# A change to a kernel

A Trainium2 kernel in raw Bass. Each change is traced through the code before it is run; then its result is given, and at the end why.

## The inputs

From the reference program:

~~~python
D_MODEL = 1024
BATCH = 1
SEQ = 1024
DEPTH = 1
DEC_BATCH = 8
DEC_SEQ = 1
PAST_LEN = 1024
PAGE_SIZE = 128
HEAD_DIM = 64
NSA_HEADS = 8
CMP_BLOCK = 32
SEL_BLOCK = 64
TOP_N = 16
WINDOW = 512
DIFF_HEADS = 4
DIFF_KV_HEADS = 2
DIFF_GROUP = DIFF_HEADS // DIFF_KV_HEADS
DIFF_VDIM = 2 * HEAD_DIM
NSA_WIDTH = NSA_HEADS * HEAD_DIM
DIFF_WIDTH = DIFF_HEADS * DIFF_VDIM
D_FF = ((8 * D_MODEL + 3 * 256 - 1) // (3 * 256)) * 256
Q_BLOCK = 128
CACHE_SIZES = (HEAD_DIM, HEAD_DIM, HEAD_DIM, HEAD_DIM, DIFF_KV_HEADS * 2 * HEAD_DIM, DIFF_KV_HEADS * DIFF_VDIM)
CACHE_W = sum(CACHE_SIZES)
WIN_W = 2 * HEAD_DIM
IN_SIZES = (NSA_WIDTH, CACHE_W, WIN_W, 3 * NSA_HEADS, DIFF_HEADS * 2 * HEAD_DIM, 2 * D_MODEL)
IN_W = sum(IN_SIZES)
FORCE_SCORE = 1e9
NEG_INF = -1e30
EPS = 1e-6
kernel_name = 'nsa_diffattn_gated_merge_step'
~~~

The reference program's inputs, by name, type and shape:

~~~text
x_prompt: float32 [1, 1024, 1024]
x_sample: float32 [8, 1, 1024]
cache_kv: float32 [1, 80, 128, 768]
state_win_kv: float32 [1, 8, 512, 128]
page_table: int32 [8, 8]
c_prompt: float32 [1, 1024]
c_sample: float32 [8, 1024]
w_ada: float32 [1, 1024, 6144]
b_ada: float32 [1, 6144]
norm1_g: float32 [1, 1024]
norm2_g: float32 [1, 1024]
w_in: float32 [1, 1024, 3992]
nsa_q_norm: float32 [1, 64]
nsa_k_norm: float32 [1, 3, 64]
nsa_cmp_wk: float32 [1, 32]
nsa_cmp_wv: float32 [1, 32]
nsa_cmp_pe: float32 [1, 32, 64]
diff_q_norm: float32 [1, 64]
diff_k_norm: float32 [1, 64]
diff_lambda: float32 [1, 4, 64]
diff_subln: float32 [1, 128]
w_br_nsa: float32 [1, 512, 1024]
w_br_diff: float32 [1, 512, 1024]
w_out: float32 [1, 1024, 1024]
w_ffn_in: float32 [1, 1024, 5632]
w_ffn_out: float32 [1, 2816, 1024]
~~~

## The kernel

This version passes the check below. Parts that the changes do not touch are left out, as marked.

~~~python
from contextlib import ExitStack
import numpy as np
from collections import namedtuple
import concourse.bass as bass
from concourse import mybir
F32 = mybir.dt.float32
F32R = mybir.dt.float32r
I32 = mybir.dt.int32
ALU = mybir.AluOpType
ACT = mybir.ActivationFunctionType
AX = mybir.AxisListType
ds = bass.ds
P = 128
D = 1024
KD = D // P
SEQ = 1024
TT = SEQ // P
# ... lines 18 to 27 left out
D_FF = 2816
# ... lines 29 to 37 left out
MC = 2 * D
TCH = NTOK // 3
assert ZCH * NZCH == ZW and TCH * 3 == NTOK
class Scope:
# ... lines 42 to 48 left out
            for x in Scope.cleared:
                self.nc.release_semaphore(x)
            for x in self.sems:
                self.nc.gpsimd.sem_clear(x)
            Scope.cleared = self.sems
        return self.stack.__exit__(*a)
    def sb(self, name, shape, dt=F32, side=None):
        return self.stack.enter_context(self.nc.sbuf_tensor(f"{self.tag}_{name}", shape, dt, side=side or self.side))
    def ps(self, name, shape, dt=F32):
        return self.stack.enter_context(self.nc.psum_tensor(f"{self.tag}_{name}", shape, dt))
    def sem(self, name):
        self.sems.append(self.nc.alloc_semaphore(f"{self.tag}_{name}"))
        return self.sems[-1]
    def pool_sem(self, name):
        return self.nc.alloc_semaphore(f"{self.tag}_{name}")
def f32(ap):
    return ap.bitcast(F32)
def modulation_and_h(nc, io, g):
    WC = 256
    NMOD = 6 * D // WC
    ZC = ZW // 8
# ... lines 70 to 76 stand in the diff
        whi = [s.sb(f"whi{i}", [P, KD, WC], F32R) for i in range(SPLITS)]
        wlo = [s.sb(f"wlo{i}", [P, KD, WC], F32R) for i in range(SPLITS)]
        c9 = s.sb("c9", [NC9, D])
        c18 = s.sb("c18", [P, KD, 2 * NC9], F32R)
        pick = s.sb("pick", [2 * NC9, NC9])
        mod = [s.sb(f"mod{i}", [2 * NC9, WC]) for i in range(2)]
        x = s.sb("x", [P, TT, D])
        xs = c9[0:NDEC, :]
        ssq = s.sb("ssq", [P, TT + 1])
        rstd = s.sb("rstd", [P, TT + 1])
        rows64 = s.sb("rows64", [64, P])
        biasT = s.sb("biasT", [P, 6 * KD])
        hf = s.sb("hf", [P, 3, 512])
        junk = hf[:].rearrange("p a b -> p (a b)")[:, 0:D]
        aT = s.sb("aT", [P, KD, NC9])
        hs = s.sb("hs", [P, KD, NDEC])
        pc = s.ps("pc", [P, KD, NC9])
        pm = [s.ps(f"pm{i}", [2 * NC9, WC]) for i in range(3)]
        pt = [s.ps(f"pt{i}", [P, 512]) for i in range(3)]
        pq = s.ps("pq", [P, 2, NC9])
        c_in, rows_in, w_in = s.sem("c_in"), s.sem("rows_in"), [s.sem(f"w_in{i}") for i in range(RAWS)]
        x_in, xs_in = [s.pool_sem(f"x_in{t}") for t in range(TT)], s.pool_sem("xs_in")
# ... lines 99 to 104 left out
        w_all = io["w_in"][0].rearrange("(k p) n -> p k n", p=P)
# ... lines 106 to 108 left out
        with nc.Block() as block:
            @block.sync
            def _(sp):
# ... lines 112 to 116 left out
                for p, (kind, n) in enumerate(SEQUENCE):
                    if p >= RAWS:
                        old, k = SEQUENCE[p - RAWS]
# ... lines 120 to 123 left out
                    if kind == "w":
                        sp.dma_start(wr[p % RAWS][:], w_ada[:, :, n * WC:(n + 1) * WC]).then_inc(w_in[p % RAWS], 16)
                    else:
                        sp.dma_start(wr[p % RAWS][:, :, 0:ZC], w_all[:, :, n * ZC:(n + 1) * ZC]).then_inc(w_in[p % RAWS], 16)
                load_constants(sp, io, g)
                sp.dma_start(g.graw0[:], w_all[:, :, C_M:C_M + P]).then_inc(g.graw_in, 16)
            def loaded(engine, m):
                engine.wait_ge(w_in[m % RAWS], m // RAWS * 16 + 16)
            @block.gpsimd
            def _(pool):
                pool.wait_ge(w_in[1], 16)
# ... lines 135 to 139 left out
            def _(act):
# ... lines 141 to 159 left out
                for p, (kind, n) in enumerate(SEQUENCE):
                    if kind == "w":
# ... lines 162 to 164 left out
                        act.activation(whi[n % SPLITS][:], wr[p % RAWS][:], ACT.Copy).then_inc(w_hi, 1)
# ... lines 166 to 174 left out
            def _(pe):
# ... lines 176 to 185 left out
                def mod_transposed(m):
                    pe.wait_ge(pm_read, place["w", m] + 1)
                    if m:
                        pe.wait_ge(modT_sb, m)
                    for q in range(2):
                        mm = pe.matmul(pq[:, q, :], mod[m % 2][:, q * P:(q + 1) * P], pick[:], start=True, stop=True)
                    mm.then_inc(modT_ps, 1)
# ... lines 193 to 200 left out
                        mm.then_inc(h_ps, 1)
                for p, (kind, n) in enumerate(SEQUENCE):
                    if p >= 3:
                        pe.wait_ge(pm_read, p - 2)
                    if kind == "w":
                        pe.wait_ge(w_lo, n + 1)
                        for k in range(KD):
                            for q, b in enumerate((whi, wlo)):
                                mm = pe.matmul(pm[p % 3][:], c18[:, k, :], b[n % SPLITS][:, k, :], start=(k == 0 and q == 0), stop=(k == KD - 1 and q == 1))
                    else:
                        loaded(pe, p)
                        pe.wait_ge(coef, 3)
                        for k in range(KD):
                            mm = pe.matmul(pm[p % 3][0:NDEC, 0:ZC], hs[:, k, :], wr[p % RAWS][:, k, 0:ZC], start=(k == 0), stop=(k == KD - 1))
                    mm.then_inc(pm_full, 1)
                    if p and SEQUENCE[p - 1][0] == "w":
                        mod_transposed(SEQUENCE[p - 1][1])
                    if p == UNIT0 - 1:
                        pe.wait_ge(xn_done, 1)
                        for k in range(KD):
                            mm = pe.transpose(pc[:, k, 0:NDEC], xs[:, k * P:(k + 1) * P], g.ident[0:NDEC, 0:NDEC])
                        mm.then_inc(hs_ps, 1)
                    turned(unit_at(p))
                mod_transposed(NMOD - 1)
            @block.vector
            def _(dve):
                dve.memset(ssq[:], 0.0).then_inc(ss0, 1)
                dve.wait_ge(g.const_ready, 2)
                dve.tensor_tensor(pick[:], g.ident[0:2 * NC9, 0:NC9], g.ident[0:2 * NC9, NC9:2 * NC9], ALU.add).then_inc(picked, 1)
                dve.wait_ge(cT_ps, 1)
                dve.tensor_copy(c18[:, :, 0:NC9], pc[:]).then_inc(cT_done, 1)
                dve.wait_ge(cT_done, 1)
                dve.tensor_tensor(c18[:, :, NC9:2 * NC9], pc[:], f32(c18[:, :, 0:NC9]), ALU.subtract).then_inc(cT_done, 1)
                dve.wait_ge(r_ps, 1)
                dve.tensor_copy(g.gT[:], pt[0][:, 0:16]).then_inc(r_done, 1)
                dve.tensor_copy(biasT[:], pt[0][:, 16:64]).then_inc(r_done, 1)
                dve.wait_ge(r_done, 2)
                def read(p):
                    kind, n = SEQUENCE[p]
                    dve.wait_ge(pm_full, p + 1)
                    if kind == "w":
                        if n >= 2:
                            dve.wait_ge(modT_ps, n - 1)
                        dve.tensor_copy(mod[n % 2][:], pm[p % 3][:]).then_inc(pm_read, 1)
                    else:
                        dve.tensor_copy(g.zd[:, n * ZC:(n + 1) * ZC], pm[p % 3][0:NDEC, 0:ZC]).then_inc(pm_read, 1)
                def mod_biased(m):
                    dve.wait_ge(modT_ps, m + 1)
                    dve.tensor_tensor(g.modT[:, 2 * m:2 * m + 2, :], pq[:], biasT[:, 2 * m:2 * m + 2].unsqueeze(2).broadcast_to([P, 2, NC9]),
                                      ALU.add).then_inc(modT_sb, 1)
# ... lines 251 to 270 left out
                for p, (kind, n) in enumerate(SEQUENCE):
                    if kind == "w":
                        dve.wait_ge(w_hi, n + 1)
                        dve.tensor_tensor(wlo[n % SPLITS][:], wr[p % RAWS][:], f32(whi[n % SPLITS][:]), ALU.subtract).then_inc(w_lo, 1)
                    if p >= 1:
                        read(p - 1)
                    if p >= 2 and SEQUENCE[p - 2][0] == "w":
                        mod_biased(SEQUENCE[p - 2][1])
                    if p == RATE + 1:
                        dve.wait_ge(modT_sb, RATE)
                        dve.scalar_tensor_tensor(out=aT[:], in0=g.modT[:, KD:2 * KD, :], scalar=1.0,
                                                 in1=g.gT[:, 0:KD].unsqueeze(2).broadcast_to([P, KD, NC9]), op0=ALU.add, op1=ALU.mult).then_inc(coef, 1)
                        dve.wait_ge(sq_done, TT + 1)
                        dve.tensor_scalar(rstd[:], ssq[:], 1.0 / D, EPS, ALU.mult, ALU.add).then_inc(rstd_done, 1)
                        dve.wait_ge(std_done, 1)
                        dve.reciprocal(rstd[:], rstd[:]).then_inc(rstd_done, 1)
                        dve.wait_ge(rstd_done, 2)
                        dve.tensor_scalar(xs, xs, rstd[0:NDEC, TT:TT + 1], None, ALU.mult).then_inc(xn_done, 1)
                    if RATE + 1 <= p <= RATE + 4:
                        for t in range(2 * (p - RATE - 1), 2 * (p - RATE)):
                            normalised(t)
                    high_h(unit_at(p, 3))
                    if p == UNIT0:
                        decode_h()
                read(len(SEQUENCE) - 1)
                for m in range(NMOD - 2, NMOD):
                    mod_biased(m)
Z_AHEAD = 4
Z_ORDER = [4, 5, 0, 1, 2, 3]
def project_token_major(nc, io, g, a):
    NM6 = ZW // ZCH
    ORDER = Z_ORDER
    g.tsel = a.sb("tsel", [P, SEQ])
    g.twin = a.sb("twin", [P, WINDOW + P])
    g.tcmp = a.sb("tcmp", [P, TT * 32])
    g.seen = a.sb("seen", [P, TT * 32])
    g.rs = a.sb("rs", [P, TT, NG])
    rs = g.rs
    with Scope(nc, "z") as s:
        raw, hi0, lo0 = g.zraw[:], g.zhi[:], g.zlo[:]
        whi = [hi0, s.sb("whi1", [P, KD, ZCH], F32R)[:]]
        wlo = [lo0, s.sb("wlo1", [P, KD, ZCH], F32R)[:]]
        sq = [s.sb(f"sq{i}", [P, 8 * HD]) for i in range(2)]
        iot = s.sb("iot", [P, SEQ], I32)
        acc = g.z_banks + [s.ps(f"acc{i}", [P, 512]) for i in range(2)]
        w_in, raw_free, w_hi, w_lo = s.sem("w_in"), s.sem("raw_free"), s.sem("w_hi"), s.sem("w_lo")
        acc_full, z_done = s.sem("acc_full"), s.sem("z_done")
        sqd, ssd, means, roots, chain, rs_q, gat = (s.sem(x) for x in ("sqd", "ssd", "means", "roots", "chain", "rs_q", "gat"))
        iota, tabs, keeps, qp = s.sem("iota"), s.sem("tabs"), s.sem("keeps"), s.sem("qp")
        w = io["w_in"][0].rearrange("(k p) n -> p k n", p=P)
        closing = {1: ((C_QD, 8, 14),), 3: ((C_QN, NH, 0),), 5: ((C_SK, 1, 8), (C_DK, 4, 9), (C_WK, 1, 13))}
        units = [(n, t) for n in range(NM6) for t in range(TT)]
        turns = {u: i for i, u in enumerate((n, t) for n, t in units if n in closing)}
        with nc.Block() as block:
            @block.sync
            def _(sp):
                for n, c in enumerate(ORDER):
                    if n >= 2:
                        sp.wait_ge(raw_free, n - 1)
                        sp.dma_start(raw, w[:, :, c * ZCH:(c + 1) * ZCH]).then_inc(w_in, 16)
# ... lines 331 to 366 left out
            def _(act):
                for u, (n, t) in enumerate(units):
                    c = ORDER[n]
                    act.wait_ge(acc_full, u + 1)
                    act.activation(g.z[:, t, c * ZCH:(c + 1) * ZCH], acc[u % 6][:, 0:ZCH], ACT.Copy).then_inc(z_done, 1)
# ... lines 372 to 387 left out
            def _(dve):
# ... lines 389 to 393 left out
                def split(n):
                    j = n % 2
                    if n >= 2:
                        dve.wait_ge(w_in, n * 16 - 16)
# ... lines 398 to 459 left out
def prepare_keys(nc, io, g, a):
# ... lines 461 to 465 left out
    with Scope(nc, "keys") as s:
# ... lines 467 to 479 left out
        with nc.Block() as block:
            @block.scalar
            def _(act):
# ... lines 483 to 486 left out
                for i in range(6):
                    own = upper[i % 2]
                    act.wait_ge(kt, i // 2 + 1)
                    act.activation(g.kk[i][own, :], pk[i // 2 % 2][own, :], ACT.Copy).then_inc(khi, 1)
# ... lines 491 to 599 left out
def attention(nc, io, g):
    items, jobs = attention_stream()
    NU = 2 * TT
# ... lines 603 to 621 left out
    start, earlier, at_bank, holder = [], [], 0, [None] * BANKS
# ... lines 623 to 633 left out
    with Scope(nc, "nsa") as s:
# ... lines 635 to 673 left out
        with nc.Block() as block:
# ... lines 675 to 813 left out
            def _(act):
                def evacuate(t):
# ... lines 816 to 819 left out
                    act.activation(probT[t % 2][:, 0:n, :].rearrange("p a b -> p (a b)"), tp[0][:, 0:n * P],
                                   ACT.Copy).then_inc(tp_act, 1)
                def finish_two(t):
# ... lines 823 to 825 left out
                    act.activation(g.z[:, i, j * 2 * HD + C_QD:(j + 1) * 2 * HD + C_QD], o, ACT.Copy, scale=share2[:, i, 0:1]).then_inc(d_step, 1)
# ... lines 827 to 839 left out
                for n, (kind, x) in enumerate(items):
                    if kind == "queries":
                        h, half = x
                        act.wait_ge(q_ps, 2 * h + half + 1)
                        act.activation(qhi[h % 2][:, half * HALF:(half + 1) * HALF], sc[:, start[n]:start[n] + HALF], ACT.Copy).then_inc(q_hi, 1)
                    if kind == "two queries":
                        y, half = x
                        act.wait_ge(q2_ps, 2 * y + half + 1)
                        act.activation(q2hi[y % 2][:, half * HALF:(half + 1) * HALF], sc[:, start[n]:start[n] + HALF], ACT.Copy).then_inc(q2_hi, 1)
# ... lines 849 to 873 left out
            def _(dve):
# ... lines 875 to 887 left out
                def shares_of_two(t):
                    jb = jobs[t]
                    f, i, at, gate = jb.at // 4, jobs[t].tile, jb.at % NU - 3, jb.head * 3 + 1
# ... lines 891 to 897 left out
                    dve.tensor_tensor(r, r, g.G[:, low:high + 1:high - low, gate:gate + 2], ALU.mult).then_inc(shares, 1)
# ... lines 899 to 1029 left out
def tail(nc, io, g):
    KB = NH * HD // P
    NU = 4 * KB + 1
    NF = D_FF // P
    NO = 3 * KD
    LASTP = SEQ - 2 * TCH
    with Scope(nc, "tail") as s:
        pair = lambda a: a.rearrange("p (i k n) -> p i k n", i=2, n=P)
        raw, whi, wlo = pair(g.br_raw[:]), pair(g.br_hi[:]), pair(g.br_lo[:])
        raw, whi, wlo = ([a[:, i] for i in range(2)] for a in (raw, whi, wlo))
        gate = [a[:].rearrange("p (b t) -> p b t", b=2) for a in g.gates]
        flat = lambda a: a.rearrange("p k t -> p (k t)")
        chunk = [g.wo0[:]] + [g.wo14[:, i * 2048:(i + 1) * 2048] for i in range(4)] + [g.wo57[:, i * 2048:(i + 1) * 2048] for i in range(3)]
        wo_hi = [a[:, 0:1024].rearrange("p (k n) -> p k n", k=KD) for a in chunk]
        wo_lo = [a[:, 1024:2048].rearrange("p (k n) -> p k n", k=KD) for a in chunk]
        wo_raw = [g.raw1[:, i * KD:(i + 1) * KD, :] for i in range(2)]
        x2T = g.x2T[:]
        slots = [g.x_slots[:, i * D:(i + 1) * D] for i in range(4)] + [g.gates[1][:, i * D:(i + 1) * D] for i in range(2)]
        xt = [slots[t] if t < 6 else slots[t - 6] for t in range(TT)]
        xst = slots[2][0:NDEC, :]
        temp = [g.gates[0][:, i * TCH:(i + 1) * TCH] for i in range(6)]
        sq, part, rstd, t_n = temp[0:2], temp[2:4], temp[4], [temp[5], g.t1[:]]
        raw_u = [g.gates[1][:, 0:2 * D].rearrange("p (k n) -> p k n", k=2 * KD), g.raw1[:]]
        uhi = [g.uhi0[:], chunk[0].rearrange("p (k n) -> p k n", k=2 * KD)]
        ulo = [g.ulo0[:], chunk[1].rearrange("p (k n) -> p k n", k=2 * KD)]
        raw_o = [g.raw_o[:, i * D:(i + 1) * D] for i in range(2)]
        ohi, olo = [chunk[3 + i][:, 0:D] for i in range(2)], [chunk[3 + i][:, D:2 * D] for i in range(2)]
        a_hi = [g.wo57[:, 2 * i * NTOK:(2 * i + 1) * NTOK] for i in range(2)]
# ... lines 1058 to 1064 stand in the diff
        b_br = [bank[:, i, :] for i in range(6)]
        b_turn = [bank[:, i, :] for i in range(2, 8)]
        b_out = [bank[:, i, :] for i in (6, 7, 0, 1)]
        b_x = [bank[:, i, :] for i in (2, 3)]
# ... lines 1069 to 1075 stand in the diff
        wo_in, wo_hi_done, wo_split = [s.sem(f"wo_in{i}") for i in range(2)], s.sem("wo_hi_done"), s.sem("wo_split")
        x_in = [s.pool_sem(f"tail_x_in{t}") for t in range(TT + 1)]
        xT_ps, xT_sb, out_full, comb, d8_done = (s.sem(x) for x in ("xT_ps", "xT_sb", "out_full", "comb", "d8_done"))
        sq_done, added, ss_ps, mean, root, rs = (s.sem(x) for x in ("sq_done", "added", "ss_ps", "mean", "root", "rs"))
        t_done, h_hi_done, h_ready, hs_st, coef = (s.sem(x) for x in ("t_done", "h_hi_done", "h_ready", "hs_st", "coef"))
        u_in, o_in = [s.sem(f"u_in{i}") for i in range(2)], [s.sem(f"o_in{i}") for i in range(2)]
        raw_u_free, raw_o_free, u_hi_done, u_ready, o_hi_done, o_ready = (
            s.sem(x) for x in ("raw_u_free", "raw_o_free", "u_hi_done", "u_ready", "o_hi_done", "o_ready"))
        gate_full, val_full, silu_done, a_done, a_hi_done, a_ready = (
            s.sem(x) for x in ("gate_full", "val_full", "silu_done", "a_done", "a_hi_done", "a_ready"))
        o_full, o_read, tot0, fin_s, y_ps = (s.sem(x) for x in ("o_full", "o_read", "tot0", "fin_s", "y_ps"))
        y_sb, y_out = [s.sem(f"y_sb{i}") for i in range(2)], [s.sem(f"y_out{i}") for i in range(4)]
        w_a = io["w_br_nsa"][0].rearrange("(k p) n -> p k n", p=P)
        w_b = io["w_br_diff"][0].rearrange("(k p) n -> p k n", p=P)
        w_out = io["w_out"][0].rearrange("(k p) n -> p k n", p=P)
        gate_v = io["gate_d"].rearrange("(b r) t -> r b t", b=2)
        x_v = io["x_prompt"][0].rearrange("(t p) d -> p t d", p=P)
        w_u = io["w_ffn_in"][0].rearrange("(k p) n -> p k n", p=P)
        w_o = io["w_ffn_out"][0]
        y_v = io["y_p"][0].rearrange("(t p) d -> p t d", p=P)
        cols = [C_QN + k * P for k in range(KB)] + [C_QD + k * P for k in range(KB)]
        tok = lambda c: slice(c * TCH, (c + 1) * TCH)
        rows = lambda t: P if t < TT else NDEC
        part_w = lambda c: TCH if c < 2 else LASTP
        comb_at = lambda u: u + 1 if u < 2 * KD else 2 * (u + 1) - 2 * KD
        MERGED = KD + 2
        NORM_AT = {3: (0, 1, 2), 4: (3, 4, 5), 5: (6, 7)}
        BR_ALL = 6 * KD
        def oT(u):
            if u < NU - 1:
                half = slice(u // KD * 512, u // KD * 512 + 512)
                return b_turn[u % 6], g.oT_hi[:, u % KD, half], g.oT_lo[:, u % KD, half]
            return (b_turn[u % 6][:, 0:2 * KB * NDEC].rearrange("p (k t) -> p k t", k=2 * KB), g.oT_hi[:, :, SEQ:NTOK],
                    g.oT_lo[:, :, SEQ:NTOK])
        def channel(a, n):
            return a[:, n, :] if isinstance(n, int) else a[:, ds(n, 1), :].rearrange("p a t -> p (a t)")
        with nc.Block() as block:
            @block.sync
            def _(sp):
                with sp.Fori(0, KD // 2) as i:
                    for j in range(2):
                        n = i * 2 + j
# ... lines 1118 to 1123 stand in the diff
                    sp.dma_start(wo_raw[n % 2], w_out[:, :, n * P:(n + 1) * P]).then_inc(wo_in[n % 2], 16)
                with sp.Fori(0, NF // 2) as i:
                    for j in range(2):
                        f = i * 2 + j
                        sp.wait_ge(raw_u_free, f + 1)
                        sp.dma_start(raw_u[j][:, 0:KD, :], w_u[:, :, ds(f * P, P)]).then_inc(u_in[j], 16)
                        sp.dma_start(raw_u[j][:, KD:2 * KD, :], w_u[:, :, ds(f * P + D_FF, P)]).then_inc(u_in[j], 16)
                        sp.wait_ge(raw_o_free, f + 1)
                        sp.dma_start(raw_o[j], w_o[ds(f * P, P), :]).then_inc(o_in[j], 16)
                for t in range(TT + 1):
# ... lines 1134 to 1149 stand in the diff
                for t in range(4, 6):
                    pool.dma_start(xt[t], x_v[:, t, :]).then_inc(x_in[t], 16)
                for t in range(6, 8):
                    pool.wait_ge(xT_sb, 2 * (t - 6) + 2)
                    pool.dma_start(xt[t], x_v[:, t, :]).then_inc(x_in[t], 16)
                pool.wait_ge(xT_sb, 6)
                pool.dma_start(xst, io["x_sample"].rearrange("b t d -> (b t) d")).then_inc(x_in[TT], 16)
            def act_merge(act):
                def hi_branch(n, j, round):
                    act.wait_ge(w_in[j], round * 32 + 32)
                    act.wait_ge(w_free, n + 1)
                    act.activation(whi[j], raw[j], ACT.Copy).then_inc(w_hi, 1)
                def hi_merged(n, j):
                    act.wait_ge(merged, n + 1)
                    act.activation(channel(m_hi, n), gate[j][:, 0, :], ACT.Copy).then_inc(m_hi_done, 1)
                for u in range(NU):
                    act.wait_ge(oT_ps, u + 1)
                    act.activation(oT(u)[1], oT(u)[0], ACT.Copy).then_inc(oT_hi_done, 1)
                    if u == 3:
                        hi_branch(0, 0, 0)
                act.wait_ge(oT_split, NU)
                hi_branch(1, 1, 0)
                with act.Fori(0, KD // 2 - 1) as i:
# ... lines 1173 to 1176 left out
            def act_output(act):
                def hi_output_weights(n):
                    act.wait_ge(wo_in[n % 2], n // 2 * 16 + 16)
                    act.activation(wo_hi[n], wo_raw[n % 2], ACT.Copy).then_inc(wo_hi_done, 1)
                def x_evacuated(v):
                    t, half = v // 2, v % 2
                    act.wait_ge(xT_ps, v + 1)
                    if v < 2 * TT:
                        act.activation(x2T[:, half * 4:half * 4 + 4, t * P:(t + 1) * P], b_x[v % 2].rearrange("p (k t) -> p k t", k=4),
                                       ACT.Copy).then_inc(xT_sb, 1)
                    else:
                        act.activation(x2T[:, :, SEQ:NTOK], b_x[v % 2][:, 0:KD * NDEC].rearrange("p (k t) -> p k t", k=KD),
                                       ACT.Copy).then_inc(xT_sb, 1)
# ... lines 1190 to 1236 left out
            def hi_hidden(act, f, j):
                act.wait_ge(u_in[j], (f - j) * 16 + 32)
                act.activation(uhi[j], raw_u[j], ACT.Copy).then_inc(u_hi_done, 1)
            def silu(act, f, j, c):
# ... lines 1241 to 1243 left out
                act.activation(sg[(j + c) % 2], pg[(j + c) % 2][:, 0:TCH], ACT.Silu).then_inc(silu_done, 1)
            def act_ffn(act):
                def hi_output(f, j):
                    act.wait_ge(o_in[j], (f - j) * 8 + 16)
                    act.activation(ohi[j], raw_o[j], ACT.Copy).then_inc(o_hi_done, 1)
                def silus(f, j):
                    silu(act, f, j, 0)
                    hi_output(f, j)
                    for c in range(1, 3):
                        silu(act, f, j, c)
                hi_output(0, 0)
                for c in range(1, 3):
                    silu(act, 0, 0, c)
                with act.Fori(0, NF // 2 - 1) as i:
                    for j in range(2):
                        f = i * 2 + j
                        act.wait_ge(val_full, f * 3 + 3)
                        hi_hidden(act, f + 2, j)
                        silus(f + 1, 1 - j)
                silus(NF - 1, 1)
# ... lines 1264 to 1272 stand in the diff
                act_output(act)
                act_ffn(act)
            def pe_merge(pe):
                def turned(u):
                    if u >= 6:
                        pe.wait_ge(oT_split, u - 5)
                    if u < NU - 1:
                        col = cols[u % KD]
                        for q in range(4):
                            mm = pe.transpose(b_turn[u % 6][:, q * P:(q + 1) * P], g.z[:, u // KD * 4 + q, col:col + P], g.ident[:])
                    else:
                        for k in range(2 * KB):
                            mm = pe.transpose(b_turn[u % 6][:, k * NDEC:(k + 1) * NDEC], g.zdo[:, k * P:(k + 1) * P],
                                              g.ident[0:NDEC, 0:NDEC])
                    mm.then_inc(oT_ps, 1)
                def branch(j, c, b):
                    for k in range(b * KB, (b + 1) * KB):
                        for q, (w, o) in enumerate(((whi, g.oT_hi), (wlo, g.oT_hi), (whi, g.oT_lo))):
                            mm = pe.matmul(b_br[c * 2 + b][:, 0:TCH], w[j][:, k, :], o[:, k, tok(c)],
                                           start=(k == b * KB and q == 0), stop=(k == (b + 1) * KB - 1 and q == 2))
# ... lines 1293 to 1313 left out
                with pe.Fori(0, KD // 2 - 1) as i:
# ... lines 1315 to 1325 left out
            def pe_output(pe):
# ... lines 1327 to 1342 left out
                for u in range(3 * KD):
                    c, n = u // KD, u % KD
                    if n == 0:
                        pe.wait_ge(m_split, KD + c)
# ... lines 1347 to 1364 left out
            def hidden(pe, f, j, before=None):
                pe.wait_ge(u_ready, f + 1)
                for c in range(3):
# ... lines 1368 to 1372 left out
                    for v, (banks, full) in enumerate(((pg, gate_full), (pv, val_full))):
# ... lines 1374 to 1380 left out
                        if before is not None:
                            output(pe, before, 1 - j, 2 * c + v)
            def output(pe, f, j, p):
                if p == 0:
                    pe.wait_ge(o_ready, f + 1)
                c = p // 2
                pe.wait_ge(a_ready, f * 3 + c + 1)
                for k in range(p % 2 * 4, p % 2 * 4 + 4):
                    u = c * KD + k
                    pe.wait_ge(o_read, f * NO + u + 1)
                    for q, (a, w) in enumerate(((a_hi, ohi), (a_hi, olo), (a_lo, ohi))):
                        mm = pe.matmul(po[u % 4][:, 0:TCH], w[j][:, k * P:(k + 1) * P], a[j][:, tok(c)], start=(q == 0), stop=(q == 2))
                    mm.then_inc(o_full, 1)
            def pe_ffn(pe):
                def back(t):
                    c = (t * P + P - 1) // TCH
                    if t < TT:
                        pe.wait_ge(o_read, (NF - 1) * NO + (c + 1) * KD + 4)
                    else:
                        pe.wait_ge(fin_s, 2)
                    for half, banks in enumerate((pg, pv)):
                        if t >= 2:
                            pe.wait_ge(y_sb[half], t - 1)
                        for q in range(4):
                            mm = pe.transpose(banks[t % 2][0:rows(t), q * P:(q + 1) * P], x2T[:, half * 4 + q, t * P:t * P + rows(t)], g.ident[:])
                        mm.then_inc(y_ps, 1)
                hidden(pe, 0, 0)
                with pe.Fori(0, NF // 2 - 1) as i:
                    hidden(pe, i * 2 + 1, 1, before=i * 2)
                    hidden(pe, i * 2 + 2, 0, before=i * 2 + 1)
                hidden(pe, NF - 1, 1, before=NF - 2)
                for p in range(4):
                    output(pe, NF - 1, 1, p)
# ... lines 1414 to 1422 stand in the diff
                pe_merge(pe)
                pe_output(pe)
                pe_ffn(pe)
            def dve_merge(dve):
                def lo_branch(n, j):
                    dve.wait_ge(w_hi, n + 1)
                    dve.tensor_tensor(wlo[j], raw[j], f32(whi[j]), ALU.subtract).then_inc(w_lo, 1)
                    dve.wait_ge(w_lo, n + 1)
                    dve.sem_inc(raw_free, 1)
                def gated_product(n, j, c, b):
                    dve.wait_ge(br_full, n * 6 + c * 2 + b + 1)
                    gt = gate[j][:, b, tok(c)]
                    dve.tensor_tensor(gt, b_br[c * 2 + b][:, 0:TCH], gt, ALU.mult).then_inc(prod, 1)
                def merge(n, j, round):
                    lo_branch(n + 1, 1 - j)
                    dve.wait_ge(gate_in[j], round * 16 + 16)
                    for c in range(3):
                        for b in range(2):
                            gated_product(n, j, c, b)
                    dve.sem_inc(w_free, 1)
                    dve.wait_ge(prod, n * 6 + 12)
                    dve.tensor_tensor(gate[j][:, 0, :], gate[j][:, 0, :], gate[j][:, 1, :], ALU.add).then_inc(merged, 1)
                    dve.wait_ge(m_hi_done, n + 1)
                    dve.tensor_tensor(channel(m_lo, n), gate[j][:, 0, :], f32(channel(m_hi, n)), ALU.subtract).then_inc(m_split, 1)
                    dve.wait_ge(m_split, n + 1)
                    dve.sem_inc(gate_free, 1)
                def merge_last(n, j):
                    dve.wait_ge(gate_in[j], n // 2 * 16 + 16)
                    for c in range(3):
# ... lines 1452 to 1454 left out
                        both, first, second = m_hi[:, n, tok(c)], gate[j][:, 0, tok(c)], gate[j][:, 1, tok(c)]
# ... lines 1456 to 1459 left out
                        dve.tensor_tensor(m_lo[:, n, tok(c)], first, f32(both), ALU.subtract).then_inc(m_split, 1)
# ... lines 1461 to 1463 left out
                dve.sem_inc(gate_free, 2)
# ... lines 1465 to 1476 left out
                with dve.Fori(0, KD // 2 - 1) as i:
# ... lines 1478 to 1484 left out
            def split_hidden(dve, f, j):
                dve.wait_ge(u_hi_done, f + 1)
                dve.tensor_tensor(ulo[j], raw_u[j], f32(uhi[j]), ALU.subtract).then_inc(u_ready, 1)
                dve.wait_ge(u_ready, f + 1)
                dve.sem_inc(raw_u_free, 1)
            def activated(dve, f, j, c):
# ... lines 1491 to 1493 left out
                dve.tensor_tensor(av[b], pv[b][:, 0:TCH], sg[b], ALU.mult).then_inc(a_done, 1)
            def dve_output(dve):
# ... lines 1496 to 1514 left out
                def rooted(c):
# ... lines 1516 to 1518 left out
                    dve.tensor_scalar(rstd, b_ss, 1.0 / D, EPS, ALU.mult, ALU.add).then_inc(mean, 1)
# ... lines 1520 to 1593 left out
            def dve_ffn(dve):
                def split_output(f, j):
                    dve.wait_ge(o_hi_done, f + 1)
                    dve.tensor_tensor(olo[j], raw_o[j], f32(ohi[j]), ALU.subtract).then_inc(o_ready, 1)
                    dve.wait_ge(o_ready, f + 1)
                    dve.sem_inc(raw_o_free, 1)
                def gated(f, j, before=None):
                    for c in range(3):
                        n = f * 3 + c
                        if before is not None:
                            accumulate(before, 2 * c)
# ... lines 1605 to 1611 left out
                        if before is not None:
                            accumulate(before, 2 * c + 1)
                        if c == 1:
                            split_output(f, j)
                def accumulate(f, p):
                    c = p // 2
                    for k in range(p % 2 * 4, p % 2 * 4 + 4):
                        u = c * KD + k
                        here = x2T[:, k, c * TCH:c * TCH + part_w(c)]
                        dve.wait_ge(o_full, f * NO + u + 1)
                        mm = dve.scalar_tensor_tensor(out=here, in0=po[u % 4][:, 0:part_w(c)], scalar=g.modT[:, 5 * KD + k, NDEC:NC9], in1=here,
                                                      op0=ALU.mult, op1=ALU.add)
                        if c < 2:
                            mm.then_inc(o_read, 1)
                    if c == 2:
                        four = total_s[:, p % 2 * 4:p % 2 * 4 + 4, :]
                        dve.tensor_tensor(four, four, bank[:, 4:8, LASTP:TCH], ALU.add).then_inc(o_read, 4)
                dve.wait_ge(tot0, 1)
                gated(0, 0)
                with dve.Fori(0, NF // 2 - 1) as i:
                    for j in range(2):
                        f = i * 2 + j
                        dve.wait_ge(val_full, f * 3 + 3)
                        split_hidden(dve, f + 2, j)
                        gated(f + 1, 1 - j, before=f)
                gated(NF - 1, 1, before=NF - 2)
                for p in range(4):
# ... lines 1639 to 1657 stand in the diff
                dve_merge(dve)
                dve_output(dve)
                dve_ffn(dve)
def load_constants(act, io, g):
    gains = [io["nsa_q_norm"][0:1, :]] + [io["nsa_k_norm"][0, i:i + 1, :] for i in range(3)] + \
        [io["diff_k_norm"][0:1, :], io["diff_q_norm"][0:1, :]]
    for i, gn in enumerate(gains):
        act.dma_start(g.gain[:, i, :], gn.broadcast_to([P, HD])).then_inc(g.loads, 16)
    act.dma_start(g.subln[:], io["diff_subln"][0:1, :].broadcast_to([P, 2 * HD])).then_inc(g.loads, 16)
    act.dma_start(g.lamb[:].rearrange("p a b -> p (a b)"),
                  io["diff_lambda"].rearrange("l a b -> l (a b)").broadcast_to([P, 4 * HD])).then_inc(g.loads, 16)
    for q in range(4):
        quarter = slice(32 * q, 32 * q + 32)
        act.dma_start(g.pe4[quarter, :], io["nsa_cmp_pe"][0]).then_inc(g.loads, 16)
        act.dma_start(g.wcol[quarter, 0:1], io["nsa_cmp_wk"].rearrange("l c -> c l")).then_inc(g.loads, 16)
        act.dma_start(g.wcol[quarter, 1:2], io["nsa_cmp_wv"].rearrange("l c -> c l")).then_inc(g.loads, 16)
def gates_and_decode(nc, io, g):
    NM = MC // P
    NP = NDEC // 2
    R = 16
    NW = WINDOW // P
# ... lines 1679 to 1684 left out
    with Scope(nc, "dec") as s:
# ... lines 1686 to 1688 left out
        gate = [s.sb(f"gate{i}", [P, TCH]) for i in range(3)]
# ... lines 1690 to 1751 left out
        w_in = [s.pool_sem(f"w_in{i}") for i in range(2)]
# ... lines 1753 to 1766 left out
        nm_done, nmT_ps, diag_done, mb_ps, shifted, exps, sums, pv, o_done = (
            s.sem(x) for x in ("nm_done", "nmT_ps", "diag_done", "mb_ps", "shifted", "exps", "sums", "pv", "o_done"))
        o_out, od_in = s.pool_sem("o_out"), s.sem("od_in")
        z_in, z_hi, z_lo, z_early = s.sem("z_in"), s.sem("z_hi"), s.sem("z_lo"), s.sem("z_early")
        w = io["w_in"][0].rearrange("(k p) n -> p k n", p=P)
# ... lines 1772 to 1774 left out
        with nc.Block() as block:
            @block.sync
            def _(sp):
# ... lines 1778 to 1783 left out
                for p in range(NP):
                    pages = []
                    for x in range(2):
# ... lines 1787 to 1791 left out
                        for pg in range(NPAGE):
                            n = (2 * p + x) * NPAGE + pg
                            page = sp.value_load(ptab[0:1, n:n + 1], min_val=0, max_val=io["cache_kv"].shape[1] - 1)
                            sp.dma_start(kin[:, x, pg, :], io["cache_kv"][0, ds(page, 1), :, 0:KW].rearrange("a p c -> (a p) c")
# ... lines 1796 to 1798 left out
                    if p >= 2:
                        sp.wait_ge(pv, 2 * (p - 1))
                    for x in range(2):
                        rows = io["state_win_kv"][0, 2 * p + x].rearrange("(t p) c -> p t c", p=P)
                        sp.dma_start(kwin[:, :, x, :], rows[:, :, 0:HD]).then_inc(wk_in, 16)
                        sp.dma_start(wval[p % 2][:, :, x, :], rows[:, :, HD:2 * HD]).then_inc(wv_in[p % 2], 16)
                    if p:
                        sp.wait_ge(pv, 2 * p)
# ... lines 1807 to 1814 left out
                    for x in range(2):
                        for pg in range(NPAGE):
                            n = (2 * p + x) * NPAGE + pg
                            page = sp.value_load(ptab[0:1, n:n + 1], min_val=0, max_val=io["cache_kv"].shape[1] - 1)
                            sp.dma_start(vin[:, x, pg, :], io["cache_kv"][0, ds(page, 1), :, KW:CACHE_W].rearrange("a p c -> (a p) c")
# ... lines 1820 to 1833 left out
            def _(pool):
                def load_weights(n):
                    if n >= 2:
                        pool.wait_ge(raw_free, n - 1)
                    pool.dma_start(raw[n % 2][:], w[:, :, C_M + n * P:C_M + (n + 1) * P]).then_inc(w_in[n % 2], 16)
# ... lines 1839 to 1867 left out
                flat = wcw[:].rearrange("p t n -> p (t n)")
                for v in range(2):
                    for j in range(4):
                        o = v * 32 + j
                        pool.tensor_copy(flat[:, o:o + 68 * (NPAGE - 1) + 1:68], g.wcmp[:, v, 28 + j:29 + j].broadcast_to([P, NPAGE])).then_inc(cst, 1)
# ... lines 1873 to 1881 left out
                for H in range(HALVES):
                    if H % 6 == 1 and H // 6 + 2 < NM:
                        load_weights(H // 6 + 2)
                    for p in range(NP):
                        h = H - OFF - STEP * p
                        if h == 0:
# ... lines 1888 to 1894 left out
                            if p:
                                pool.wait_ge(pv, 2 * p - 1)
# ... lines 1897 to 1906 left out
            def _(act):
# ... lines 1908 to 1913 left out
                def gates(G):
# ... lines 1915 to 1918 left out
                    act.activation(gate[c][:], gacc[G % 2][:, 0:TCH], ACT.Sigmoid).then_inc(acc_free, 1)
                    act.wait_ge(acc_free, G + 1)
                    act.dma_start(io["gate_d"][n * P:(n + 1) * P, c * TCH:(c + 1) * TCH], gate[c][:]).then_inc(gate_out[c], 16)
# ... lines 1922 to 1929 left out
                for H in range(HALVES):
                    if H % 2 == 0 and H:
                        gates(H // 2 - 1)
                    for p in range(NP):
# ... lines 1934 to 1941 left out
                        if 1 <= h < 1 + NY:
# ... lines 1943 to 1946 left out
                            act.activation(kT[at % 3][:], kt[at % 2][:], ACT.Copy).then_inc(kt_sb, 1)
# ... lines 1948 to 1966 left out
            def _(pe):
# ... lines 1968 to 2052 left out
                def values(p, part):
                    new = lambda at: sco[0:1, at:at + R]
                    if part == 0:
# ... lines 2056 to 2061 left out
                        mm.then_inc(pv, 1)
# ... lines 2063 to 2071 left out
                    else:
# ... lines 2073 to 2076 left out
                        if part == 3:
                            pe.matmul(odf[0:R, :], new(S_DIF + NPAGE * R), vnew[:, 256:768], start=False, stop=True).then_inc(pv, 1)
# ... lines 2079 to 2138 left out
            def _(dve):
# ... lines 2140 to 2144 left out
                def split(n):
# ... lines 2146 to 2148 left out
                    else:
                        dve.wait_ge(w_in[j], (n + 1) // 2 * 16)
# ... lines 2151 to 2311 left out
                def outputs(p):
                    dve.wait_ge(pv, 2 * p + 2)
# ... lines 2314 to 2411 left out
def trunk_step(nc, io):
    g = Globals()
    Scope.cleared = []
    with Scope(nc, "g") as s:
# ... lines 2416 to 2462 left out
        with Scope(nc, "late") as late:
# ... lines 2464 to 2467 left out
            g.gates = [late.sb(f"gate{i}", [P, 2 * NTOK]) for i in range(2)]
# ... lines 2469 to 2474 left out
            with Scope(nc, "l1") as o:
                g.x_slots = o.sb("x_slots", [P, 4 * D])
# ... lines 2477 to 2485 left out
            with Scope(nc, "l3") as o:
                o.sb("to_raw_o", [P, 4 * D + KD * NTOK + 2 * D])
                g.raw_o = o.sb("raw_o", [P, 2 * D])
                o.sb("to_act", [P, KD * NTOK - 4 * D + 4 * NTOK])
                g.act = o.sb("act", [P, 4 * TCH])
            tail(nc, io, g)
_OUTS = [("y_p", (1, SEQ, D)), ("y_s", (NDEC, 1, D)), ("kv_p", (1, 1, SEQ, CACHE_W)),
         ("kv_s", (1, NDEC, 1, CACHE_W)), ("win_p", (1, 1, WINDOW, 128)), ("win_s", (1, NDEC, WINDOW, 128))]
_SCRATCH = [("mod_d", (NC9, 6 * D)), ("gate_d", (MC, NTOK)), ("x2_d", (SEQ, D)), ("x2s_d", (NDEC, D)), ("new_d", (NDEC, C_G - C_CK)), ("dec_d", (NDEC * 8, 5 * HD))]
# ... lines 2495 to 2513 left out
~~~

## The check

Each version is built for the chip and then run in the instruction-level simulator with its race detector on. The run must end, and the outputs must be finite and agree with the reference within bounds. A version can fail by a data race, a semaphore race, a deadlock, NaN or inf, wrong values, a read of memory that it has not written, or a refusal by the build. The simulator fills memory that was never written with NaN and refuses most reads of bytes that still belong to an earlier tile.

## Change 1, to the kernel above

~~~diff
--- before.py
+++ after.py
@@ -70,7 +70,7 @@
     NZ = ZW // ZC
     RAWS, SPLITS = 3, 3
     RATE, UNIT0 = 8, 12
-    SEQUENCE = [("w", m) for m in range(12)] + [x for i in range(NZ) for x in (("w", 12 + i), ("z", i))] + [("w", m) for m in range(12 + NZ, NMOD)]
+    SEQUENCE = [("w", m) for m in range(NMOD)] + [("z", i) for i in range(NZ)]
     place = {x: p for p, x in enumerate(SEQUENCE)}
     with Scope(nc, "mod") as s:
         wr = [s.sb(f"wr{i}", [P, KD, WC]) for i in range(RAWS)]
@@ -1058,7 +1058,7 @@
         a_lo = [g.wo57[:, (2 * i + 1) * NTOK:(2 * i + 2) * NTOK] for i in range(2)]
         sg = [g.act[:, i * TCH:(i + 1) * TCH] for i in range(2)]
         av = [g.act[:, (2 + i) * TCH:(3 + i) * TCH] for i in range(2)]
-        y = [flat(r)[:, i * D:(i + 1) * D] for r in raw_u for i in range(2)]
+        y = [flat(r)[:, i * D:(i + 1) * D] for r in raw_u for i in range(2)] + raw_o + slots[0:3]
         aT, hs, d8, total_s, ones = g.aT, g.hs, g.d8, g.total_s, g.ones
         m_hi, m_lo = h_hi, h_lo = g.words_hi, g.words_lo
         bank = s.ps("bank", [P, 8, 512])
@@ -1069,7 +1069,7 @@
         b_ss = bank[:, 4, 0:TCH]
         pg, pv = [bank[:, i, :] for i in (2, 0)], [bank[:, i, :] for i in (3, 1)]
         po = [bank[:, 4 + i, :] for i in range(4)]
-        w_in, gate_in = [s.sem(f"w_in{i}") for i in range(2)], [s.pool_sem(f"tail_gate_in{i}") for i in range(2)]
+        w_in, gate_in = [s.sem(f"w_in{i}") for i in range(2)], [s.sem(f"gate_in{i}") for i in range(2)]
         oT_ps, oT_hi_done, oT_split = s.sem("oT_ps"), s.sem("oT_hi_done"), s.sem("oT_split")
         raw_free, w_hi, w_lo, w_free, gate_free = (s.sem(x) for x in ("raw_free", "w_hi", "w_lo", "w_free", "gate_free"))
         br_full, prod, merged, m_hi_done, m_split = (s.sem(x) for x in ("br_full", "prod", "merged", "m_hi_done", "m_split"))
@@ -1118,6 +1118,8 @@
                         sp.wait_ge(raw_free, n + 1)
                         sp.dma_start(raw[j][:, 0:KB, :], w_a[:, :, ds(n * P, P)]).then_inc(w_in[j], 16)
                         sp.dma_start(raw[j][:, KB:2 * KB, :], w_b[:, :, ds(n * P, P)]).then_inc(w_in[j], 16)
+                        sp.wait_ge(gate_free, n + 1)
+                        sp.dma_start(gate[j], gate_v[ds(n * P, P), :, :]).then_inc(gate_in[j], 16)
                 for n in range(KD):
                     if n >= 2:
                         sp.wait_ge(wo_split, n - 1)
@@ -1134,16 +1136,12 @@
                     for i in range(2):
                         sp.wait_ge(y_sb[i], t + 1)
                     sp.dma_start(y_v[:, t, :] if t < TT else io["y_s"].rearrange("b t d -> (b t) d"),
-                                 y[t % 4][0:rows(t)]).then_inc(y_out[t % 4], 16)
+                                 y[t][0:rows(t)]).then_inc(y_out[t % 4], 16)
                 for i in range(4):
                     sp.wait_ge(y_out[i], 16 * len(range(i, TT + 1, 4)))
             @block.gpsimd
             def _(pool):
-                with pool.Fori(0, KD // 2) as i:
-                    for j in range(2):
-                        n = i * 2 + j
-                        pool.wait_ge(gate_free, n + 1)
-                        pool.dma_start(gate[j], gate_v[ds(n * P, P), :, :]).then_inc(gate_in[j], 16)
+                pool.wait_ge(m_split, 2)
                 for t in range(4):
                     pool.dma_start(xt[t], x_v[:, t, :]).then_inc(x_in[t], 16)
                 pool.wait_ge(m_split, MERGED)
@@ -1264,9 +1262,7 @@
                 act.wait_ge(u_ready, NF)
                 for t in range(TT + 1):
                     act.wait_ge(y_ps, 2 * t + 1)
-                    if t >= 4:
-                        act.wait_ge(y_out[t % 4], t // 4 * 16)
-                    act.activation(y[t % 4][0:rows(t), 0:512], pg[t % 2][0:rows(t), :], ACT.Copy).then_inc(y_sb[0], 1)
+                    act.activation(y[t][0:rows(t), 0:512], pg[t % 2][0:rows(t), :], ACT.Copy).then_inc(y_sb[0], 1)
             @block.scalar
             def _(act):
                 act_merge(act)
@@ -1414,9 +1410,11 @@
                 pe.wait_ge(a_done, 3 * NF + 2)
                 for t in range(2):
                     back(t)
-                for p in range(4, 6):
-                    output(pe, NF - 1, 1, p)
-                for t in range(2, TT + 1):
+                output(pe, NF - 1, 1, 4)
+                for t in range(2, 5):
+                    back(t)
+                output(pe, NF - 1, 1, 5)
+                for t in range(5, TT + 1):
                     back(t)
             @block.tensor
             def _(pe):
@@ -1639,19 +1637,19 @@
                     accumulate(NF - 1, p)
                 def returned(t):
                     dve.wait_ge(y_ps, 2 * t + 2)
-                    if t >= 4:
-                        dve.wait_ge(y_out[t % 4], t // 4 * 16)
-                    dve.tensor_copy(y[t % 4][0:rows(t), 512:D], pv[t % 2][0:rows(t), :]).then_inc(y_sb[1], 1)
+                    dve.tensor_copy(y[t][0:rows(t), 512:D], pv[t % 2][0:rows(t), :]).then_inc(y_sb[1], 1)
                 for t in range(2):
                     returned(t)
-                for p in range(4, 6):
-                    accumulate(NF - 1, p)
+                accumulate(NF - 1, 4)
+                for t in range(2, 5):
+                    returned(t)
+                accumulate(NF - 1, 5)
                 dve.wait_ge(o_read, NF * NO + 4)
                 dve.tensor_tensor(total_s[:], total_s[:], g.modT[:, 5 * KD:6 * KD, 0:NDEC], ALU.mult).then_inc(fin_s, 1)
                 dve.wait_ge(fin_s, 1)
                 late = x2T[:, :, SEQ:NTOK]
                 dve.tensor_tensor(late, late, total_s[:], ALU.add).then_inc(fin_s, 1)
-                for t in range(2, TT + 1):
+                for t in range(5, TT + 1):
                     returned(t)
             @block.vector
             def _(dve):
~~~

### Trace

1. The hunks, in order.
- Hunk 1: `SEQUENCE` becomes all `("w", m)`, then all `("z", i)`. It feeds the slots `wr[p % 3]`, the banks `pm[p % 3]`, `place`, and every loop over `SEQUENCE`.
- Hunk 2: `y` grows to nine buffers: four in `raw_u`, two in `raw_o`, three in `slots[0:3]`.
- Hunk 3: `gate_in` changes from `pool_sem` to `s.sem`.
- Hunk 4: SP gains the gate loads, behind `gate_free`.
- Hunk 5: SP stores `y[t]`; Pool loses the gate loop and gains `pool.wait_ge(m_split, 2)`.
- Hunk 6: ACT drops its `y_out` wait and writes `y[t]`.
- Hunk 7: PE runs output 4, back 2..4, output 5, back 5..8.
- Hunk 8: DVE mirrors that order and drops its `y_out` wait.

2. Hunk 1, sizes. `NMOD = 6*1024/256 = 24`. `ZC = ZW // 8`, so `NZ` is 8 when ZW divides evenly, and the sequence has 32 entries. Before: w0..w11 at p=0..11, then w12, z0, ..., w19, z7 at p=12..27, then w20..w23 at p=28..31. After: w0..w23 at p=0..23 and z0..z7 at p=24..31. The last entry was w23 and is now z7.

3. First trips. Positions 0 to 12 are unchanged, so `RATE + 1 = 9`, `UNIT0 - 1 = 11` and `decode_h()` at p=12 see the same state. At p=9 `mod_biased(7)` takes `modT_sb` to 8, which meets `dve.wait_ge(modT_sb, RATE)`. The first z now comes at p=24, later than `decode_h`, so its `coef` wait of 3 gets no harder. The SP waits for reuse of `wr` (lines 120 to 123) are left out; the visible head uses `SEQUENCE[p - RAWS]`, so it follows the new order.

4. Does the transition w23 to z0 block? PE at p=23 issues w23's matmuls, then `mod_transposed(22)`: it needs `pm_read` 23, given by DVE's `read(22)` at p=23, and `modT_sb` 22, given by `mod_biased(21)` there. PE at p=24 issues z0, then `mod_transposed(23)`: `pm_read` 24 comes from `read(23)` at DVE p=24, and `modT_sb` 23 from `mod_biased(22)` at p=24. DVE at p=25 does `read(24)` and, since `SEQUENCE[23][0] == "w"`, `mod_biased(23)`, which waits `modT_ps` 24. Every wait has a source and nothing hangs here.

5. What do the unchanged epilogues do? PE has, after the loop, `mod_transposed(NMOD - 1)`. In the old order the loop reached only m=22 (p=31, previous entry w22), so the epilogue supplied m=23. In the new order m=23 was done at p=24, so the epilogue does it a second time. DVE has `for m in range(NMOD - 2, NMOD): mod_biased(m)`. Formerly the loop ended with `SEQUENCE[29]` = w21, so 22 and 23 remained. Now all 24 are done by p=25, and 22 and 23 are repeated.

6. Counts in the repeats. The second `mod_transposed(23)` waits `pm_read >= 24` and `modT_sb >= 23`. Both were met by the time DVE had passed p=24. It then writes both halves of `pq` and increments `modT_ps` to 25. The repeated `mod_biased(22)` waits `modT_ps >= 23`, met at PE p=23, and reads `pq[:]`. The repeated `mod_biased(23)` waits `modT_ps >= 24`, met at PE p=24.

7. Is the PE's second write of `pq` ordered with DVE's repeated reads? After z7's matmuls PE increments `pm_full` to 32, possibly runs `turned(unit_at(31))`, then writes `pq`. DVE does `read(31)` on `pm_full` 32 and then reads `pq` in `mod_biased(22)`. The path from PE to DVE stops at `pm_full` 32, which precedes the PE write. The path from DVE to PE would need `modT_sb` 25 or more, but PE asks for 23. The unseen body of `turned` stands before the write; nothing printed in `mod_transposed` waits on the repeated read. A matmul write and a VectorE read of one PSUM region are therefore unordered. The Trainium skill's PSUM page says such a TensorE write and VectorE read in the same bank and quadrant at once is a collision that hardware does not arbitrate.

8. Independently of timing, what value does the repeated `mod_biased(22)` give? `pq` holds chunk 23 from PE p=24 on, and `mod[1]` still holds chunk 23, so the second PE write brings the same numbers. The instruction writes `g.modT[:, 44:46, :]` from `pq` plus `biasT[:, 44:46]`. Those columns lie in 5*KD..6*KD = 40..47, which `accumulate` uses as its scalar through `g.modT[:, 5 * KD + k, NDEC:NC9]`. Chunk 22's modulation is replaced by chunk 23's, a wrong value at k=4 and 5. That would be seen only at the final comparison.

9. Could the first `mod_biased(23)` read race the second PE write too? PE at p=31 waited `pm_read` 29, incremented by `read(28)` at DVE p=29, behind the p=25 read on a strict FIFO. That pair is held apart; only the repeats are loose.

10. Hunks 3 to 5, gates. DVE does `sem_inc(gate_free, 2)` and one more increment per merge. SP for n=2 asks `gate_free` 3, after `merge(0)`; the weights of n=2 are already issued, so `lo_branch(2)` within `merge(1)` can run. For n=3 the weights follow `merge(0)` and are needed by `merge(1)`. No cycle. Each gate slot keeps its own `gate_in[j]`.

11. Hunks 7 and 8. TCH is 1032/3 = 344. For t=2,3,4 the index `c = (t*128+127)//344` is 1, for t=5 it is 2. Thus back 2..4 need `o_read` up to `(NF-1)*NO + 20`, reached before output 4. Output 5 at u=23 needs offset 24: 4 + 16 + 4 from `accumulate(4)`. Back 5 needs 28, after `accumulate(5)`. DVE issues returned 2..4 between the two, matching PE. These close.

12. Hunks 2 and 6. `raw_o` is last read by `split_output(NF-1)` and `hi_output`, earlier than y[4]. `slots[0:3]` are read by the x transposes long before; whether another view overlaps them depends on address lines left out. The `l3` padding of 4*D at its start is consistent with keeping that area free. The SP store waits for `y_sb` t+1 on both sides, so removed `y_out` waits had only guarded reuse.

13. Weighing. The tail edits hold as far as printed. In the modulation phase the reordering leaves two epilogues that repeat finished work: PE rewrites `pq` while DVE reads it with no semaphore between them. The race detector would meet this in the first phase, before the wrong columns 44 and 45 of `modT` could be compared at the end. Expected: a data race on `pq`, with wrong values as the second fault.

Verdict before the run: it fails with a data race (chance of passing: 4 in 100).

### Result

The version failed with a data race.

~~~text
PsumBankConflict: PSUM bank conflict (core 0): DVE READ(mod_pq) and the earlier PE WRITE(mod_pq) both use PSUM bank 7, partitions 0-31, and nothing orders them: the earlier instruction is PE instruction #579 and engine DVE is only synchronized with PE instructions through #577.
Prior Instruction I-1069 :  PE Matmult out=[dt.float32@mod_pq_set+9:[[18, 128], [1, 9]]] in=[dt.float32@mod_pick_set:[[9, 18], [1, 9]], dt.float32@mod_mod1_set+128:[[256, 18], [1, 128]]] start_tensor_calc=True stop_tensor_calc=True tile_size=(32, 128) tile_position=(0, 0)  update:S[mod_modT_ps]++1
Current Instruction I-1355 : DVE TensorTensor wait:S[mod_modT_ps]>=23 out=[dt.float32@g_modT_set+396:[[432, 128], [1, 18]]] in=[dt.float32@mod_pq_set:[[18, 128], [1, 18]], dt.float32@mod_biasT_set+44:[[48, 128], [1, 2], [0, 9]]] op=AluOpType.add  update:S[mod_modT_sb]++1
~~~

## Trying a fix

Step 7 names it: I-1069, PE #579, is the repeated `mod_transposed(23)`; I-1355, waiting for 23 and writing at 396 = 44 * 9, is the repeated `mod_biased(22)`. Hunk 1 moved both into the loops, so both epilogues must go; a semaphore would leave step 8's wrong values.

~~~diff
--- before.py
+++ after.py
@@ -222,5 +222,4 @@
                         mm.then_inc(hs_ps, 1)
                     turned(unit_at(p))
-                mod_transposed(NMOD - 1)
             @block.vector
             def _(dve):
@@ -294,6 +293,4 @@
                         decode_h()
                 read(len(SEQUENCE) - 1)
-                for m in range(NMOD - 2, NMOD):
-                    mod_biased(m)
 Z_AHEAD = 4
 Z_ORDER = [4, 5, 0, 1, 2, 3]
~~~

Each chunk is now transposed and biased once: chunk 23 at PE p=24 and DVE p=25, so `modT_ps` and `modT_sb` both end at 24 and columns 44 and 45 keep chunk 22. `read(31)` still drains z7. The remaining risk is a second fault in the tail, where the early x loads and the new `y` buffers rest on unprinted addresses; the printed waits there close. Chance of passing: 85 in 100.

The patched version passed the check.

The run confirms that the patched version passes the whole check in the simulator; it was not run on a chip. Deleting both epilogues cures the fault: the repeated work is gone, the loops still handle all 24 chunks, and the new `SEQUENCE` stays. No part of the change is given up. The try's "both epilogues must go" asks for more than the fault needs. By the printed code, deleting the DVE epilogue alone would remove the unordered reads and the wrong values, because by step 9 the second PE write of `pq` is ordered after the read at DVE p=25, the last one left. The PE epilogue would then only repeat work that nothing reads; that smaller patch was not run. The tail hunks passed with the rest; none was tested alone.

## Why change 1 failed

The PSUM page of the Trainium skill gives the rule: a TensorE write and a VectorE read of one bank and quadrant need an order between them. Before the change the epilogue did first-time work, so its waits supplied that order: `mod_biased(22)` brought `modT_sb` to 23, the count for which `mod_transposed(23)` waited before it wrote `pq`.

A chip is harmed too. An overlap can raise `PSUM_COLLISION`, and even without one the repeated `mod_biased(22)` puts chunk 23's product from `pq`, with chunk 22's bias, into columns 44 and 45 of `modT` (from the code; not run).

The trace in hindsight. Step 7 decided it, on the epilogue duplication found in step 5 and the counts of step 6; these three hold. The result confirms the pair that step 7 named.

The second fault, in step 8, follows from the code but no run showed it by itself. The patched version does not have it, because the DVE epilogue is gone too.

Step 12 rested partly on left-out address lines, step 3 on the left-out waits for reuse of `wr`, and step 7 on the unseen body of `turned`. The patched version keeps the new `SEQUENCE` and the tail edits, so the check accepts them together. Step 10 did not trace the new `pool.wait_ge(m_split, 2)`, which passed with the rest.

To carry over. When a sequence that drives a software-pipelined loop is reordered, recount which items the loop now finishes and compare them with the fixed epilogue. A repeated item can find its cumulative semaphore waits already met by the first pass, so that they do not order one engine's repeat against the other's.
